# A change to a kernel

A Trainium2 kernel in raw Bass. Each change is traced through the code before it is run; then its result is given, and at the end why.

## The inputs

From the reference program:

~~~python
D_MODEL = 1024
BATCH = 1
SEQ = 128
DEPTH = 2
DEC_BATCH = 1
DEC_SEQ = 256
PAST_LEN = 128
GRID_W = 64
BLOCK_Q = 128
ROPE_BASE = 10000.0
EPS = 1e-6
N_BRANCH = 4
BRANCH_WIDTH = D_MODEL // 2
A_HEAD_DIM = 64
A_HEADS = BRANCH_WIDTH // A_HEAD_DIM
A_KV_HEADS = 2
B_GROUPS = 4
B_GROUP_DIM = BRANCH_WIDTH // B_GROUPS
B_CHUNK = 128
C_HEADS = 4
C_HEAD_DIM = BRANCH_WIDTH // C_HEADS
C_CHUNK = 128
D_HEADS = 4
D_VDIM = BRANCH_WIDTH // D_HEADS
D_HALF_DIM = D_VDIM // 2
PEER_HEADS = 8
PEER_NKEYS = 128
PEER_EXPERTS = PEER_NKEYS * PEER_NKEYS
PEER_QDIM = 256
PEER_TOPK = 16
PEER_BLOCK = 128
ALPHA = (2 * DEPTH) ** 0.25
BETA = (8 * DEPTH) ** -0.25
IN_WIDTH = sum(IN_SPLITS)
IN_SPLIT_POINTS = tuple(int(p) for p in np.cumsum(IN_SPLITS)[:-1])
kernel_name = 'hybrid_flow_backbone_step'
F32 = jnp.float32
~~~

The reference program's inputs, by name, type and shape:

~~~text
x_prompt: float32 [1, 128, 1024]
x_sample: float32 [1, 256, 1024]
cache_a_k: float32 [1, 2, 128, 2, 64]
cache_a_v: float32 [1, 2, 128, 2, 64]
cache_d_k: float32 [1, 2, 128, 4, 2, 64]
cache_d_v: float32 [1, 2, 128, 4, 128]
state_c_C: float32 [1, 2, 2, 4, 128, 128]
state_c_n: float32 [1, 2, 2, 4, 128]
state_c_m: float32 [1, 2, 2, 4]
c: float32 [1, 1024]
c_ctx: float32 [1024]
w_mod: float32 [2, 1024, 6144]
b_mod: float32 [2, 6144]
w_in: float32 [2, 1024, 9488]
attn_qk_gain: float32 [2, 2, 64]
gmlp_ws: float32 [2, 4, 128, 128]
gmlp_b: float32 [2, 4, 128]
mlstm_gate_bias: float32 [2, 2, 2, 4]
mlstm_gn: float32 [2, 4, 128]
diff_lambda: float32 [2, 4, 64]
diff_gn: float32 [2, 4, 128]
w_branch: float32 [2, 4, 512, 1024]
w_out: float32 [2, 1024, 1024]
ln_g: float32 [2, 2, 1024]
ln_b: float32 [2, 2, 1024]
peer_wq: float32 [2, 1024, 2048]
peer_keys: float32 [2, 8, 2, 128, 128]
peer_u: float32 [2, 16384, 1024]
peer_v: float32 [2, 16384, 1024]
~~~

## The kernel

This version passes the check below. Parts that the changes do not touch are left out, as marked.

~~~python
import math
from contextlib import ExitStack
import concourse.bass as bass
from concourse import mybir
DM = 1024
DEPTH = 2
P = 128
TILES = 3
T = TILES * P
KC = DM // P
BW = DM // 2
AH, AG, AD = 8, 2, 64
CH, CD = 4, 128
DH, DD, DV = 4, 64, 128
# ... lines 15 to 17 left out
PH, PKEYS, PTOP, PQ = 8, 128, 16, 128
EXPERTS = PKEYS * PKEYS
PICKS = PH * PTOP
# ... lines 21 to 44 left out
MERGE_ORDER = (0, 3, 1, 2)
MERGES = [(n, j) for n in MERGE_ORDER for j in range(KC)]
GAP = 2
C_FILL = [MERGES[GAP * g:GAP * (g + 1)] for g in range(2 * len(C_UNITS))]
LAST_MERGES = MERGES[GAP * 2 * len(C_UNITS):]
# ... lines 50 to 58 stand in the diff
    return out
def tensor_jobs():
    out = mod_jobs(0)
    for l in range(DEPTH):
        out += [("xT", l, t, hf) for t in range(TILES) for hf in range(2)]
# ... lines 64 to 66 left out
        for i in range(len(A_UNITS) + LAG_V):
# ... lines 68 to 71 left out
            if i >= LAG_V and (i - LAG_V) % AH == 0:
                out.append(("oA", l, (i - LAG_V) // AH))
# ... lines 74 to 107 left out
        out += [("out", l, hf, t) for hf in range(2) for t in range(TILES)]
        for t in range(TILES):
            out += [("x2T", l, t, 0), ("x2T", l, t, 1)]
        for t in range(TILES):
# ... lines 112 to 122 stand in the diff
    for j in jobs:
        if j[0] in HELD:
            b = HELD[j[0]][held % 2]
# ... lines 126 to 131 left out
    return out
N_PARAMS = 16
# ... lines 134 to 140 stand in the diff
            out += [(("wg", l, n, 0), ("gate", l, n, 3)), (("wb", l, n), ("br", l, n, 7)),
                    (("wg", l, n, 1), ("gate", l, n, 7))]
        out += [(("out", l, hf), ("out", l, hf, TILES - 1)) for hf in range(2)]
# ... lines 144 to 150 stand in the diff
          mlstm_gn, diff_lambda, diff_gn, w_branch, w_out, ln_g, ln_b, peer_wq, peer_keys, peer_u,
          peer_v, consts, y_prompt, y_sample, new_a_k, new_a_v, new_d_k, new_d_v, new_c_C, new_c_n,
          new_c_m):
    f32, u32 = mybir.dt.float32, mybir.dt.uint32
    ALU, ACT, X = mybir.AluOpType, mybir.ActivationFunctionType, mybir.AxisListType.X
    ctx = ExitStack()
    with ctx:
# ... lines 158 to 160 left out
        def sem(name):
            if name not in named:
                named[name] = ctx.enter_context(nc.semaphore(name))
            return named[name]
        x = sb("x", TILES * DM).rearrange("p (t d) -> p t d", t=TILES)
        hT = sb("hT", KC * T).rearrange("p (c t) -> p c t", c=KC)
        ring = sb("ring", RING * SLOT_W).rearrange("p (s n) -> p s n", s=RING)
        work = sb("work", 3076)
        cst = sb("cst", 1024 + 32)
        pars = sb("pars", 1180)
        states = sb("states", 2 * 2 * CH * (CD + 1))
        small = sb("small", 512)
# ... lines 173 to 197 left out
        merged = arena[:, d_at:d_at + KC * T].rearrange("p (c t) -> p c t", c=KC)
# ... lines 199 to 204 left out
        qTp = take(16 * T).rearrange("p (b t) -> p b t", b=16)
        keysT = take(16 * P).rearrange("p (b k) -> p b k", b=16)
        S = take(16 * PKEYS).rearrange("p (b k) -> p b k", b=16)
        cand = take(2048)
# ... lines 209 to 214 stand in the diff
        diag = work[:, 0:512].rearrange("p (h s) -> p h s", h=CH)
        kws = diag
        Mx = work[:, 512:1024].rearrange("p (h s) -> p h s", h=CH)
        Wc = work[:, 1024:1536].rearrange("p (h s) -> p h s", h=CH)
        WT = work[:, 1536:2048].rearrange("p (h s) -> p h s", h=CH)
        ND = work[:, 2048:2048 + CH * (CD + 1)].rearrange("p (h e) -> p h e", h=CH)
        tmp = work[:, 2564:2564 + 512]
        kd_flat = kTD.rearrange("p g k -> p (g k)")
        sg = kd_flat[:, 0:2 * T].rearrange("p (s k) -> p s k", s=2)
# ... lines 224 to 230 stand in the diff
        rope_cs = cst[:, 768:1024].rearrange("p (a t d) -> p a t d", a=2, t=2)
        iota16 = cst[:, 1024:1040]
# ... lines 233 to 242 left out
        c_state = states[:, 0:2 * SW].rearrange("p (a h e) -> p a h e", a=2, h=CH)
        c_new = states[:, 2 * SW:4 * SW].rearrange("p (a h e) -> p a h e", a=2, h=CH)
        modcol = small[:, 0:128].rearrange("p (l a c n) -> p l a c n", l=DEPTH, a=4, c=KC)
        silu_c = small[:, 128:144].rearrange("p (c n) -> p c n", c=KC)
# ... lines 247 to 264 left out
        idx_slot = sb("idx_slot", 2 * SLOTS, u32).rearrange("p (a s) -> p a s", a=2)
# ... lines 266 to 269 left out
        tops = states[:, 0:256].rearrange("p (b k) -> p b k", b=16)
        ixs_u = states[:, 256:512].bitcast(u32).rearrange("p (b k) -> p b k", b=16)
        ixs_f = states[:, 512:768].rearrange("p (b k) -> p b k", b=16)
        best = states[:, 768:896].rearrange("p (h k) -> p h k", h=PH)
        pos = states[:, 896:1024].bitcast(u32).rearrange("p (h k) -> p h k", h=PH)
        pos_p = states[:, 1024:1152].bitcast(u32).rearrange("p (h k) -> p h k", h=PH)
# ... lines 276 to 284 stand in the diff
        turn = turns(jobs)
        filled = [sem(f"bank{i}_filled") for i in range(8)]
        emptied = [sem(f"bank{i}_emptied") for i in range(8)]
        loads = weight_loads()
        load_at = {key: i for i, (key, _) in enumerate(loads)}
        slot_loaded = [sem(f"weights{i}_loaded") for i in range(RING)]
        def wait_filled(eng, *job):
            b, k = turn[job]
            eng.wait_ge(filled[b], k + 1)
            return bank[b]
        def wait_emptied(eng, *job):
            b, k = turn[job]
            eng.wait_ge(emptied[b], k + 1)
        def empties(eng, ins, *job):
            b, k = turn[job]
            ins.then_inc(emptied[b], 1)
            eng.wait_ge(emptied[b], k + 1)
        def slot(eng, *key):
            i = load_at[key]
            if eng is not None:
                eng.wait_ge(slot_loaded[i % RING], 16 * (i // RING + 1))
            return ring[:, i % RING, :]
        def n_of(l, t):
            return l * TILES + t
        block = ctx.enter_context(nc.Block())
        @block.sync
        def _(sp):
# ... lines 312 to 314 left out
            def load(key):
                i = load_at[key]
                if i >= RING:
                    wait_filled(sp, *loads[i - RING][1])
                dst = ring[:, i % RING, :]
                kind, l = key[0], key[1]
# ... lines 321 to 330 stand in the diff
                    _, s, w = BLOCKS[key[2]]
                    sp.dma_start(dst[:, 0:KC * w].rearrange("p (c n) -> p c n", c=KC),
                                 w_in[l, :, s:s + w].rearrange("(c p) n -> p c n", p=P))\
                      .then_inc(slot_loaded[i % RING], 16)
                    return
                elif kind == "wg":
                    s = C_GATES + key[2] * DM + key[3] * 512
                    src = w_in[l, :, s:s + 512]
                elif kind == "wb":
                    sp.dma_start(dst.rearrange("p (c n) -> p c n", c=4),
                                 w_branch[l, key[2]].rearrange("(c p) n -> p c n", p=P))\
                      .then_inc(slot_loaded[i % RING], 16)
                    return
                elif kind == "out":
                    src = w_out[l, :, key[2] * 512:(key[2] + 1) * 512]
                elif kind == "q":
                    src = peer_wq[l, :, key[2] * 512:(key[2] + 1) * 512]
                else:
                    sp.dma_start(dst[:, 0:16 * PQ].rearrange("p (b d) -> p b d", b=16),
                                 peer_keys[l].rearrange("h a k d -> k (h a) d")).then_inc(slot_loaded[i % RING], 16)
                    return
                sp.dma_start(dst.rearrange("p (c n) -> p c n", c=KC), src.rearrange("(c p) n -> p c n", p=P))\
                  .then_inc(slot_loaded[i % RING], 16)
# ... lines 354 to 360 stand in the diff
                    load(("proj", l, b))
                if l:
                    sp.wait_ge(sem("x_final"), n_of(l - 1, TILES - 1) + 1)
                pl = sem("params_loaded")
                sp.dma_start(gains, attn_qk_gain[l].rearrange("a d -> (a d)").partition_broadcast(P)).then_inc(pl, 16)
                sp.dma_start(cg_bias, mlstm_gate_bias[l].rearrange("a b h -> (a b h)").partition_broadcast(P)).then_inc(pl, 16)
                sp.dma_start(lam_v, diff_lambda[l].rearrange("a d -> (a d)").partition_broadcast(P)
                             .rearrange("p (a b d) -> p a b d", a=2, b=2)).then_inc(pl, 16)
                sp.dma_start(gn, mlstm_gn[l].rearrange("h d -> (h d)").partition_broadcast(P)).then_inc(pl, 16)
                sp.dma_start(dgn, diff_gn[l].rearrange("h d -> (h d)").partition_broadcast(P)).then_inc(pl, 16)
# ... lines 371 to 375 left out
                sp.dma_start(m_lat.rearrange("p a h -> p (a h)"),
                             state_c_m[0, l].rearrange("a h -> (a h)").partition_broadcast(P)).then_inc(pl, 16)
# ... lines 378 to 383 left out
                for b in range(RING, len(BLOCKS)):
                    load(("proj", l, b))
                for n in MERGE_ORDER:
                    load(("wg", l, n, 0))
# ... lines 388 to 394 stand in the diff
                sp.dma_start(gl1[:, 2, :], ln_g[l, 0].partition_broadcast(P)).then_inc(g1, 16)
                sp.dma_start(gl1[:, 3, :], ln_b[l, 0].partition_broadcast(P)).then_inc(g1, 16)
                for hf in range(2):
                    load(("out", l, hf))
# ... lines 399 to 415 stand in the diff
                sp.wait_ge(sem("x_final"), n_of(DEPTH - 1, t) + 1)
                sp.dma_start(y_sample[0, (t - 1) * P:t * P, :], x[:, t, :]).then_inc(sem("y_stored"), 16)
            sp.wait_ge(sem("y_stored"), 48)
        @block.tensor
        def _(pe):
            at = [0]
            def begin(*job):
                assert jobs[at[0]] == job, (jobs[at[0]], job)
                at[0] += 1
                b, k = turn[job]
                if k:
                    pe.wait_ge(emptied[b], k)
                return bank[b]
            def done(ins, *job):
                ins.then_inc(filled[turn[job][0]], 1)
            def transposes(job, srcs):
                out = begin(*job)
# ... lines 433 to 444 stand in the diff
                        wait_emptied(pe, "mod", l, j)
                        for i in range(4):
                            last = pe.matmul(out[:, 2 * i:2 * i + 2], m_stage[:, j % 2, i * P:(i + 1) * P],
                                             ident[0:2, 0:2], start=True, stop=True)
                        done(last, "mcol", l, j)
            pe.wait_ge(sem("consts_loaded"), 16)
            pe.wait_ge(sem("silu_ready"), 1)
            modulation(0)
            for l in range(DEPTH):
                if l == 0:
                    pe.wait_ge(sem("x_loaded"), 32)
                for t in range(TILES):
                    if l:
                        pe.wait_ge(sem("x_final"), n_of(l - 1, t) + 1)
                    for hf in range(2):
                        transposes(("xT", l, t, hf), [x[:, t, (4 * hf + i) * P:(4 * hf + i + 1) * P] for i in range(4)])
# ... lines 461 to 494 left out
                for t in range(TILES):
                    pe.wait_ge(sem("qa_ready"), n_of(l, t) + 1)
# ... lines 497 to 505 left out
                for i in range(n_a + LAG_V):
                    if i < n_a:
                        t, h = A_UNITS[i]
                        k0, nk = KEY_SLOTS[t][0] * P, len(KEY_SLOTS[t]) * P
                        half = slice(64 * (h % 2), 64 * (h % 2) + 64)
# ... lines 511 to 532 left out
                for t in range(TILES):
                    pe.wait_ge(sem("qd_ready"), n_of(l, t) + 1)
# ... lines 535 to 542 left out
                for i in range(n_d + LAG_V):
                    if i < n_d:
                        t, h = D_UNITS[i]
                        k0, nk = KEY_SLOTS[t][0] * P, len(KEY_SLOTS[t]) * P
                        for j in range(2):
                            half = slice(64 * j, 64 * j + 64)
# ... lines 549 to 572 left out
                for t in range(TILES):
                    pe.wait_ge(sem("vn_ready"), n_of(l, t) + 1)
# ... lines 575 to 657 left out
                for t in range(TILES):
                    pe.wait_ge(sem("x_mid"), n_of(l, t) + 1)
                    for hf in range(2):
                        transposes(("x2T", l, t, hf), [x[:, t, (4 * hf + i) * P:(4 * hf + i + 1) * P] for i in range(4)])
                for t in range(TILES):
                    for hf in range(2):
                        wait_emptied(pe, "x2T", l, t, hf)
                        transposes(("h2", l, t, hf), [hT[:, 4 * hf + i, t * P:(t + 1) * P] for i in range(4)])
                for j in range(2 * PH):
                    wq = slot(pe, "q", l, j // 4).rearrange("p (c n) -> p c n", c=KC)
                    out = begin("q", l, j)
                    for k in range(KC):
                        last = pe.matmul(out[:, 0:T], wq[:, k, (j % 4) * P:(j % 4 + 1) * P], hT[:, k, :],
                                         start=k == 0, stop=k == KC - 1)
# ... lines 672 to 677 left out
                for j in range(2 * PH):
                    wait_emptied(pe, "q", l, j)
                for t in range(TILES):
                    for i in range(4):
                        out = begin("sc", l, t, i)
                        for k in range(4):
# ... lines 684 to 691 stand in the diff
            steps = [0]
            def step(ins):
                ins.then_inc(sem("act_steps"), 1)
                steps[0] += 1
                act.wait_ge(sem("act_steps"), steps[0])
            def copy_out(job, dst, width=512, scale=None):
                src = wait_filled(act, *job)[:, 0:width]
                if len(dst.shape) == 3:
                    src = src.rearrange("p (a b) -> p a b", a=dst.shape[1])
                if scale is None:
# ... lines 702 to 709 stand in the diff
                    job = ("proj", l, b, t)
                    if name == "cg":
                        copy_out(job, cg[:, t, :], 16)
                    elif name == "ck":
                        copy_out(job, ck[:, t, :], 512, CD ** -0.5)
                    elif name == "cv":
                        copy_out(job, cv[:, t, :, 0:CD])
                    elif name == "co":
                        src = wait_filled(act, *job)
                        empties(act, act.activation(co[:, t, :], src, ACT.Sigmoid), *job)
                    else:
                        copy_out(job, {"aq": aq, "akv": akv, "dq": dq, "dk": dk, "dv": dv, "bu": bu,
                                       "bv": bv, "cq": cq}[name][:, t, :], w)
                def merge(n, j):
# ... lines 724 to 727 left out
                    empties(act, act.activation(sg[:, j % 2, :], src[:, 0:T], ACT.Sigmoid), "gate", l, n, j)
# ... lines 729 to 731 left out
                copy_out(("wsT", l), wsT)
                for t in range(TILES):
                    copy_out(("qTA", l, t), qTA[:, :, t * P:(t + 1) * P])
                for s in range(4):
                    copy_out(("kTA", l, s), kTA[:, :, s * P:(s + 1) * P], 256)
                n_a = len(A_UNITS)
                for i in range(n_a):
                    t, h = A_UNITS[i]
                    nk = len(KEY_SLOTS[t]) * P
                    if i >= 6:
                        wait_filled(act, "pTA", l, i - 6)
                    act.wait_ge(sem("a_negmax"), l * n_a + i + 1)
                    src = wait_filled(act, "sA", l, i)
                    step(act.activation(pr[:, i % 6, 0:nk], src[:, 0:nk], ACT.Exp, bias=negm[:, i:i + 1],
                                        scale=AD ** -0.5, accum_out=sums[:, i:i + 1]))
                    act.sem_inc(emptied[turn["sA", l, i][0]], 1)
# ... lines 748 to 752 left out
                for t in range(TILES):
                    copy_out(("qTD", l, t), qTD[:, :, t * P:(t + 1) * P])
# ... lines 755 to 760 left out
                for i in range(n_d + LAG_T):
                    if i < n_d:
# ... lines 763 to 768 left out
                        for j in range(2):
                            act.wait_ge(sem("d_negmax"), 2 * (l * n_d + i) + j + 1)
                            src = wait_filled(act, "sD", l, i, j)
                            step(act.activation(pr[:, (2 * i + j) % 6, 0:nk], src[:, 0:nk], ACT.Exp,
                                                bias=negm[:, 2 * i + j:2 * i + j + 1], scale=DD ** -0.5,
                                                accum_out=sums[:, 2 * i + j:2 * i + j + 1]))
                            act.sem_inc(emptied[turn["sD", l, i, j][0]], 1)
# ... lines 776 to 802 left out
                for u, (t, a) in enumerate(C_UNITS):
# ... lines 804 to 818 left out
                    for p2 in range(2):
                        src = wait_filled(act, "num", l, u, p2).rearrange("p (h e) -> p h e", h=2)[:, :, 0:CD + 1]
                        empties(act, act.copy(ND[:, 2 * p2:2 * p2 + 2, :], src), "num", l, u, p2)
                    for n, j in C_FILL[2 * u + 1]:
                        merge(n, j)
                for t in range(TILES):
                    copy_out(("yT", l, 2, t), yT[2][:, :, t * P:(t + 1) * P])
# ... lines 826 to 828 left out
                for t in range(TILES):
                    for hf in range(2):
                        copy_out(("h2", l, t, hf), h2[:, t, hf * 512:(hf + 1) * 512])
                for j in range(2 * PH):
                    copy_out(("q", l, j), qTp[:, j, :], T)
                for i in range(4):
# ... lines 835 to 847 stand in the diff
        @block.vector
        def _(v):
            steps = [0]
            def step(ins):
                ins.then_inc(sem("vec_steps"), 1)
                steps[0] += 1
                v.wait_ge(sem("vec_steps"), steps[0])
# ... lines 855 to 859 left out
            def bc(ap, shape, axis):
                return ap.unsqueeze(axis).to_broadcast(shape)
            def rope(src, n, t):
# ... lines 863 to 870 left out
                step(v.tensor_tensor(s3, s3, bc(rope_cs[:, 0, t, :], [P, n, 64], 1), ALU.mult))
                step(v.tensor_tensor(src, src, tmp[:, 0:n * 64], ALU.add))
            def rms_heads(src, n, d):
                s3 = src.rearrange("p (n d) -> p n d", n=n)
                step(v.tensor_tensor(tmp[:, 0:n * d], src, src, ALU.mult))
                step(v.tensor_reduce(ms[:, 0:n], tmp[:, 0:n * d].rearrange("p (n d) -> p n d", n=n), X, ALU.add))
                step(v.tensor_scalar(ms[:, 0:n], ms[:, 0:n], 1.0 / d, EPS, ALU.mult, ALU.add))
                inv_sqrt(n)
                step(v.tensor_tensor(s3, s3, bc(rs[:, 0:n], [P, n, d], 2), ALU.mult))
            def modulate(job, l, t, hf, which):
                src = wait_filled(v, *job)
                cond = 0 if t == 0 else 1
                for i in range(4):
                    k = 4 * hf + i
                    last = v.tensor_scalar(hT[:, k, t * P:(t + 1) * P], src[:, i * P:(i + 1) * P],
# ... lines 886 to 909 stand in the diff
                step(last)
                step(v.bn_aggr(aggr[:, 0, :], stats[:, 0:2, :].rearrange("p a s -> p (a s)")))
                step(v.tensor_scalar(ms[:, 0:1], aggr[:, 0, 1:2], EPS, None, ALU.add))
                inv_sqrt(1)
                step(v.tensor_scalar(xt, xt, aggr[:, 0, 0:1], rs[:, 0:1], ALU.subtract, ALU.mult))
                step(v.tensor_tensor(xt, xt, lg, ALU.mult))
                step(v.tensor_tensor(xt, xt, lb, ALU.add))
            v.memset(small[:, 468:472], 0.0)
# ... lines 918 to 924 stand in the diff
                    for hf in range(2):
                        modulate(("xT", l, t, hf), l, t, hf, 0)
# ... lines 927 to 930 left out
                step(v.tensor_reduce(lam_e, tmp[:, 0:128].rearrange("p (a d) -> p a d", a=2), X, ALU.add))
                v.sem_inc(sem("lam_sums"), 1)
                for t in range(TILES):
# ... lines 934 to 936 left out
                    step(v.tensor_tensor(q3, q3, bc(gains[:, 0, :], [P, AH, AD], 1), ALU.mult))
# ... lines 938 to 1018 left out
                        empties(v, v.tensor_copy(yD[:, t, :], bank[turn["oD", l, t][0]]), "oD", l, t)
# ... lines 1020 to 1066 left out
                def merge(n, j):
                    wait_emptied(v, "gate", l, n, j)
                    src = wait_filled(v, "br", l, n, j)[:, 0:T]
                    dst = merged[:, j, :] if n == MERGE_ORDER[0] else prod
# ... lines 1071 to 1080 left out
                for u, (t, a) in enumerate(C_UNITS):
# ... lines 1082 to 1097 left out
                    if u in C_UPDATES:
                        dst = m_lat[:, a, :] if t else m_out[:, a, :]
# ... lines 1100 to 1173 left out
                for hf in range(2):
                    cols = slice(hf * 512, (hf + 1) * 512)
                    for t in range(TILES):
                        src = wait_filled(v, "out", l, hf, t)
                        empties(v, v.tensor_tensor(z, src, gl1[:, 0 if t == 0 else 1, cols], ALU.mult),
                                "out", l, hf, t)
                        step(v.scalar_tensor_tensor(out=x[:, t, cols], in0=x[:, t, cols], scalar=ALPHA, in1=z,
                                                    op0=ALU.mult, op1=ALU.add))
                        v.sem_inc(sem("x_mixed"), 1)
                for t in range(TILES):
                    layer_norm(x[:, t, :], gl1[:, 2, :], gl1[:, 3, :])
                    v.sem_inc(sem("x_mid"), 1)
                for t in range(TILES):
# ... lines 1187 to 1193 stand in the diff
                    r3 = rep.rearrange("p (b k) -> p b k", b=16)
                    for b in range(16):
                        last = v.max(tops[:, b, 0:8], S[:, b, :])
                    step(last)
                    for b in range(16):
                        v.max_index(ixs_u[:, b, 0:8], tops[:, b, 0:8], S[:, b, :])
                        last = v.match_replace(r3[:, b, :], tops[:, b, 0:8], S[:, b, :], -3.0e38)
                    step(last)
                    v.sem_inc(sem("scores_used"), 1)
# ... lines 1203 to 1225 left out
                    for h in range(PH):
                        last = v.max_index(pos[:, h, 8:16], best[:, h, 8:16], q3[:, h, :])
                    step(last)
                    r4 = rep.rearrange("p (h a b) -> p h a b", h=PH, a=PTOP)
                    x4 = ixs_f.rearrange("p (h a) k -> p h a k", a=2)
                    for a, dst in ((0, e_a), (1, e_b)):
# ... lines 1232 to 1236 left out
                        step(v.tensor_tensor(r4, bc(pos_f, [P, PH, PTOP, PTOP], 3),
                                             iota16.unsqueeze(1).unsqueeze(1).to_broadcast([P, PH, PTOP, PTOP]),
                                             ALU.is_equal))
# ... lines 1240 to 1246 stand in the diff
                    v.sem_inc(sem("gate_args"), 1)
                    v.wait_ge(sem("gate_exps"), n + 1)
# ... lines 1249 to 1254 stand in the diff
                    with v.Fori(0, ROUNDS // 2) as k:
                        for half in range(2):
                            c8 = k * 2 + half
                            for j in range(SLOTS):
                                v.wait_ge(sem(f"row{j}_loaded"), (c8 + (2 * n * ROUNDS + 1)) * 16)
                                v.tensor_tensor_reduce(out=rows[:, j, :], in0=rows[:, j, :], in1=h2[:, t, :],
                                                       scale=1.0, scalar=0.0, op0=ALU.mult, op1=ALU.add,
                                                       accum_out=dots[:, half, j:j + 1])\
                                 .then_inc(sem("rows_free"), 1)
                            v.wait_ge(sem("rows_free"), c8 * SLOTS + (used0 + 2 * SLOTS))
                            v.tensor_copy(act_a[:, bass.ds(c8 * SLOTS, SLOTS)], dots[:, half, :])\
# ... lines 1266 to 1275 stand in the diff
                             .then_inc(sem("coefs_ready"), 1)
                            v.wait_ge(sem("coefs_ready"), c8 + (n * ROUNDS + 1))
                            for j in range(SLOTS):
                                v.wait_ge(sem(f"row{j}_loaded"), (c8 + (2 * n * ROUNDS + ROUNDS + 1)) * 16)
                                v.scalar_tensor_tensor(out=acc, in0=rows[:, j, :], scalar=coefs[:, half, j:j + 1],
                                                       in1=acc, op0=ALU.mult, op1=ALU.add)\
                                 .then_inc(sem("rows_free"), 1)
                                v.wait_ge(sem("rows_free"), c8 * SLOTS + (used0 + PICKS + SLOTS + j + 1))
                    v.wait_ge(sem("gl2_loaded"), 16 * (4 * l + (3 if t == 0 else 4)))
                    step(v.tensor_tensor(acc, acc, gl2[:, 0, :], ALU.mult))
                    step(v.scalar_tensor_tensor(out=x[:, t, :], in0=x[:, t, :], scalar=ALPHA, in1=acc,
# ... lines 1287 to 1294 stand in the diff
            def powers(count):
                for _ in range(count):
# ... lines 1297 to 1314 stand in the diff
                wait_emptied(g, "proj", l, BLK["akv"], 0)
                kv = sem("kv_stored")
# ... lines 1317 to 1322 left out
                powers(2 * TILES)
# ... lines 1324 to 1328 left out
                with nc.allow_non_contiguous_dma("one column of the states"):
                    for a in range(2):
                        g.dma_start(new_c_n[0, l, a].rearrange("h d -> d h"), c_new[:, a, :, CD]).then_inc(st, 16)
                g.dma_start(new_c_m[0, l].rearrange("a h -> (a h)").unsqueeze(0),
                            m_out[0:1].rearrange("p a h -> p (a h)")).then_inc(st, 16)
                powers(TILES)
                powers(TILES)
                for t in range(TILES):
                    n = n_of(l, t)
                    g.wait_ge(sem("idx_ready"), n + 1)
# ... lines 1339 to 1362 stand in the diff
        "state_c_m", "c", "c_ctx", "w_mod", "b_mod", "w_in", "attn_qk_gain", "gmlp_ws", "gmlp_b",
        "mlstm_gate_bias", "mlstm_gn", "diff_lambda", "diff_gn", "w_branch", "w_out", "ln_g", "ln_b",
        "peer_wq", "peer_keys", "peer_u", "peer_v"]
_OUTS = [(1, P, DM), (1, 2 * P, DM), (1, DEPTH, P, AG, AD), (1, DEPTH, P, AG, AD), (1, DEPTH, P, DH, 2, DD),
         (1, DEPTH, P, DH, DV), (1, DEPTH, 2, CH, CD, CD), (1, DEPTH, 2, CH, CD), (1, DEPTH, 2, CH)]
# ... lines 1368 to 1406 left out
~~~

## The check

Each version is built for the chip and then run in the instruction-level simulator with its race detector on. The run must end, and the outputs must be finite and agree with the reference within bounds. A version can fail by a data race, a semaphore race, a deadlock, NaN or inf, wrong values, a read of memory that it has not written, or a refusal by the build. The simulator fills memory that was never written with NaN and refuses most reads of bytes that still belong to an earlier tile.

## Change 1, to the kernel above

~~~diff
--- before.py
+++ after.py
@@ -50,9 +50,13 @@
 assert [n for n, _ in LAST_MERGES] == [2] * KC
 SLOTS = 8
 ROUNDS = PICKS // SLOTS
-def mod_jobs(l):
+MODS = 12
+EARLY_MODS = 4
+PE_ROUNDS = 4
+PE_PICKS = PE_ROUNDS * SLOTS
+def mod_jobs(l, first=0, last=MODS):
     out = []
-    for j in range(12):
+    for j in range(first, last):
         out.append(("mod", l, j))
         if j // 2 in (0, 1, 3, 4):
             out.append(("mcol", l, j))
@@ -112,11 +116,16 @@
             out += [("h2", l, t, 0), ("h2", l, t, 1)]
         out += [("q", l, j) for j in range(2 * PH)]
         out += [("kT", l, i) for i in range(4)]
-        out += [("sc", l, t, i) for t in range(TILES) for i in range(4)]
+        out += [("sc", l, 0, i) for i in range(4)]
         if l + 1 < DEPTH:
-            out += mod_jobs(l + 1)
+            out += mod_jobs(l + 1, 0, EARLY_MODS)
+        out += [("sc", l, 1, i) for i in range(4)]
+        if l + 1 < DEPTH:
+            out += mod_jobs(l + 1, EARLY_MODS)
+        out += [("sc", l, 2, i) for i in range(4)]
+        out += [("vsum", l, t, hf) for t in range(TILES - 1) for hf in range(2)]
     return out
-HELD = {"oA": (6, 7), "oD": (6, 7)}
+HELD = {"oA": (6, 7), "oD": (6, 7), "vsum": (6, 7)}
 BANKS = 6
 def turns(jobs):
     used, out, i, held = [0] * 8, {}, 0, 0
@@ -134,7 +143,7 @@
 RING = 3
 SLOT_W = KC * 512
 def weight_loads():
-    out = [(("mod", 0, j), ("mod", 0, j)) for j in range(12)]
+    out = [(("mod", 0, j), ("mod", 0, j)) for j in range(MODS)]
     for l in range(DEPTH):
         out += [(("proj", l, b), ("proj", l, b, TILES - 1)) for b in range(len(BLOCKS))]
         for n in MERGE_ORDER:
@@ -144,7 +153,7 @@
         out += [(("q", l, c), ("q", l, 4 * c + 3)) for c in range(4)]
         out += [(("keys", l), ("kT", l, 3))]
         if l + 1 < DEPTH:
-            out += [(("mod", l + 1, j), ("mod", l + 1, j)) for j in range(12)]
+            out += [(("mod", l + 1, j), ("mod", l + 1, j)) for j in range(MODS)]
     return out
 def build(nc, x_prompt, x_sample, cache_a_k, cache_a_v, cache_d_k, cache_d_v, state_c_C, state_c_n,
           state_c_m, c, c_ctx, w_mod, b_mod, w_in, attn_qk_gain, gmlp_ws, gmlp_b, mlstm_gate_bias,
@@ -209,6 +218,7 @@
         rep = take(2048)
         rows = take(SLOTS * DM).rearrange("p (s d) -> p s d", s=SLOTS)
         acc = take(DM)
+        spread_w = qTp.rearrange("p b t -> p (b t)")[:, 0:PE_PICKS * P].rearrange("p (k q) -> p k q", k=PE_PICKS)
         gl2 = hT.rearrange("p c t -> p (c t)").rearrange("p (a d) -> p a d", a=3)
         pr = work[:, 0:6 * 384].rearrange("p (s k) -> p s k", s=6)
         pt = work[:, 6 * 384:8 * 384].rearrange("p (s k) -> p s k", s=2)
@@ -224,7 +234,7 @@
         prod = kd_flat[:, 2 * T:3 * T]
         z = work[:, 0:512]
         m_stage = work[0:2, 0:1024].rearrange("p (s n) -> p s n", s=2)
-        b_stage = work[0:2, 1024:2048].rearrange("p (s n) -> p s n", s=2)
+        b_stage = work[0:1, 1024:2048].rearrange("p (s n) -> p s n", s=2)
         ident, ones = cst[:, 0:128], cst[:, 128:256]
         tri = cst[:, 256:512].rearrange("p (a t) -> p a t", a=2)
         negmask = cst[:, 512:768].rearrange("p (a t) -> p a t", a=2)
@@ -276,9 +286,9 @@
         pos_f = states[:, 1152:1280].rearrange("p (h k) -> p h k", h=PH)
         e_a = states[:, 1280:1408].rearrange("p (h k) -> p h k", h=PH)
         e_b = states[:, 1408:1536].rearrange("p (h k) -> p h k", h=PH)
-        idx = states[:, 1536:1664].bitcast(u32)
-        act_a = states[:, 1664:1792]
-        coef = states[:, 1792:1920]
+        idx = states[:, 1536:1792].bitcast(u32).rearrange("p (a k) -> p a k", a=2)
+        act_a = states[:, 1792:1920]
+        coef = states[:, 1920:2048]
         bank = [ctx.enter_context(nc.psum_tensor(f"bank{i}", [P, 512], f32))[:, :] for i in range(8)]
         mod_dram = nc.dram_tensor("mod_rows", (DEPTH, 2, 6 * DM), f32, kind="Internal").ap()
         jobs = tensor_jobs()
@@ -321,10 +331,10 @@
                 if kind == "mod":
                     j = key[2]
                     if j >= 2 or l:
-                        wait_emptied(sp, "mod", *((l, j - 2) if j >= 2 else (l - 1, 10 + j)))
+                        wait_filled(sp, "mod", *((l, j - 2) if j >= 2 else (l - 1, MODS - 2 + j)))
                     if l and j == 0:
                         sp.wait_ge(sem("x_mixed"), 2 * TILES * l)
-                    sp.dma_start(b_stage[:, j % 2, :], b_mod[l, j * 512:(j + 1) * 512].partition_broadcast(2))\
+                    sp.dma_start(b_stage[:, j % 2, :], b_mod[l, j * 512:(j + 1) * 512].unsqueeze(0))\
                       .then_inc(sem(f"b_mod{j % 2}_loaded"), 16)
                     src = w_mod[l, :, j * 512:(j + 1) * 512]
                 elif kind == "proj":
@@ -354,7 +364,7 @@
             with nc.allow_non_contiguous_dma("columns of small vectors"):
                 sp.dma_start(cond_raw[:, :, 0], c_ctx.rearrange("(c p) -> p c", p=P)).then_inc(sem("cond_loaded"), 16)
                 sp.dma_start(cond_raw[:, :, 1], c[0].rearrange("(c p) -> p c", p=P)).then_inc(sem("cond_loaded"), 16)
-            for j in range(12):
+            for j in range(MODS):
                 load(("mod", 0, j))
             for l in range(DEPTH):
                 for b in range(RING):
@@ -388,7 +398,8 @@
                     load(("wb", l, n))
                     load(("wg", l, n, 1))
                 wait_filled(sp, "yT", l, 2, TILES - 1)
-                sp.wait_ge(sem("mod_stored"), 16 * 12 * (l + 1))
+                for i in range(2):
+                    sp.wait_ge(sem(f"mod_stored{i}"), 16 * MODS // 2 * (l + 1))
                 g1 = sem("gl1_loaded")
                 for n in range(2):
                     sp.dma_start(gl1[:, n, :], mod_dram[l, n, 2 * DM:3 * DM].partition_broadcast(P)).then_inc(g1, 16)
@@ -399,17 +410,20 @@
                 for k in range(4):
                     load(("q", l, k))
                 load(("keys", l))
+                if l + 1 < DEPTH:
+                    for j in range(RING):
+                        load(("mod", l + 1, j))
                 wait_filled(sp, "q", l, 2 * PH - 1)
                 wait_filled(sp, "h2", l, TILES - 1, 1)
                 g2 = sem("gl2_loaded")
                 sp.dma_start(gl2[:, 0, :], mod_dram[l, 0, 5 * DM:6 * DM].partition_broadcast(P)).then_inc(g2, 16)
                 sp.dma_start(gl2[:, 1, :], ln_g[l, 1].partition_broadcast(P)).then_inc(g2, 16)
                 sp.dma_start(gl2[:, 2, :], ln_b[l, 1].partition_broadcast(P)).then_inc(g2, 16)
+                if l + 1 < DEPTH:
+                    for j in range(RING, MODS):
+                        load(("mod", l + 1, j))
                 sp.wait_ge(sem("x_final"), n_of(l, 0) + 1)
                 sp.dma_start(gl2[:, 0, :], mod_dram[l, 1, 5 * DM:6 * DM].partition_broadcast(P)).then_inc(g2, 16)
-                if l + 1 < DEPTH:
-                    for j in range(12):
-                        load(("mod", l + 1, j))
             sp.wait_ge(sem("x_final"), n_of(DEPTH - 1, 0) + 1)
             sp.dma_start(y_prompt[0], x[:, 0, :]).then_inc(sem("y_stored"), 16)
             for t in (1, 2):
@@ -433,12 +447,14 @@
                 for i, s in enumerate(srcs):
                     last = pe.transpose(out[:, i * P:(i + 1) * P], s, ident)
                 done(last, *job)
-            def modulation(l):
-                for j in range(12):
+            def modulation(l, first=0, last_j=MODS):
+                for j in range(first, last_j):
                     out = begin("mod", l, j)
+                    pe.wait_ge(sem(f"b_mod{j % 2}_loaded"), 16 * (MODS // 2 * l + j // 2 + 1))
+                    pe.matmul(out[0:2, :], ones[0:1, 0:2], b_stage[:, j % 2, :], start=True, stop=False)
                     w = slot(pe, "mod", l, j).rearrange("p (c n) -> p c n", c=KC)
                     for k in range(KC):
-                        last = pe.matmul(out[0:2, :], silu_c[:, k, :], w[:, k, :], start=k == 0, stop=k == KC - 1)
+                        last = pe.matmul(out[0:2, :], silu_c[:, k, :], w[:, k, :], start=False, stop=k == KC - 1)
                     done(last, "mod", l, j)
                     if j // 2 in (0, 1, 3, 4):
                         out = begin("mcol", l, j)
@@ -684,8 +700,23 @@
                             last = pe.matmul(out[:, k * P:(k + 1) * P], qTp[:, 4 * i + k, t * P:(t + 1) * P],
                                              keysT[:, 4 * i + k, :], start=True, stop=True)
                         done(last, "sc", l, t, i)
-                if l + 1 < DEPTH:
-                    modulation(l + 1)
+                    if l + 1 < DEPTH and t < 2:
+                        modulation(l + 1, *((0, EARLY_MODS) if t == 0 else (EARLY_MODS, MODS)))
+                for t in range(TILES - 1):
+                    n = n_of(l, t)
+                    out = [begin("vsum", l, t, hf) for hf in range(2)]
+                    pe.wait_ge(sem("weights_spread"), l * (TILES - 1) + t + 1)
+                    for c8 in range(PE_ROUNDS):
+                        for j in range(SLOTS):
+                            i = c8 * SLOTS + j
+                            pe.wait_ge(sem(f"row{j}_loaded"), (2 * n * ROUNDS + ROUNDS + c8 + 1) * 16)
+                            for hf in range(2):
+                                last = pe.matmul(out[hf], spread_w[:, i, :], rows[:, j, hf * 512:(hf + 1) * 512],
+                                                 start=i == 0, stop=i == PE_PICKS - 1)
+                            last.then_inc(sem("rows_free"), 1)
+                    pe.wait_ge(sem("rows_free"), (2 * n + 1) * PICKS + SLOTS + PE_PICKS)
+                    for hf in range(2):
+                        pe.sem_inc(filled[turn["vsum", l, t, hf][0]], 1)
             assert at[0] == len(jobs)
         @block.scalar
         def _(act):
@@ -702,8 +733,31 @@
                     empties(act, act.copy(dst, src), *job)
                 else:
                     empties(act, act.mul(dst, src, scale), *job)
+            def modulation(l, first=0, last_j=MODS):
+                if l and first == 0:
+                    act.wait_ge(sem("x_mixed"), 2 * TILES * l)
+                for j in range(first, last_j):
+                    src = wait_filled(act, "mod", l, j)
+                    if j >= 2 or l:
+                        act.wait_ge(sem(f"mod_stored{j % 2}"), 16 * (MODS // 2 * l + j // 2))
+                        jj, ll = (j - 2, l) if j >= 2 else (MODS - 2 + j, l - 1)
+                        if jj // 2 in (0, 1, 3, 4):
+                            wait_filled(act, "mcol", ll, jj)
+                    empties(act, act.copy(m_stage[:, j % 2, :], src[0:2, :]), "mod", l, j)
+                    act.dma_start(mod_dram[l, :, j * 512:(j + 1) * 512], m_stage[:, j % 2, :])\
+                       .then_inc(sem(f"mod_stored{j % 2}"), 16)
+                    if j // 2 in (0, 1, 3, 4):
+                        src = wait_filled(act, "mcol", l, j)
+                        a = {0: 0, 1: 1, 3: 2, 4: 3}[j // 2]
+                        dst = modcol[:, l, a, 4 * (j % 2):4 * (j % 2) + 4, :].rearrange("p c n -> p (c n)")
+                        if a % 2:
+                            last = act.activation(dst, src[:, 0:8], ACT.Identity, bias=1.0)
+                        else:
+                            last = act.copy(dst, src[:, 0:8])
+                        empties(act, last, "mcol", l, j)
             act.wait_ge(sem("cond_loaded"), 32)
             act.activation(silu_c, cond_raw, ACT.Sigmoid).then_inc(sem("cond_sigmoid"), 1)
+            modulation(0)
             for l in range(DEPTH):
                 def project(b, t):
                     name, _, w = BLOCKS[b]
@@ -835,13 +889,20 @@
                     copy_out(("kT", l, i), keysT[:, 4 * i:4 * i + 4, :])
                 for t in range(TILES):
                     n = n_of(l, t)
-                    if t:
-                        act.wait_ge(sem("scores_used"), n)
-                    for i in range(4):
-                        copy_out(("sc", l, t, i), S[:, 4 * i:4 * i + 4, :])
+                    if t == 0:
+                        for i in range(4):
+                            copy_out(("sc", l, t, i), S[:, 4 * i:4 * i + 4, :])
+                        if l + 1 < DEPTH:
+                            modulation(l + 1, 0, EARLY_MODS)
+                    if t + 1 < TILES:
+                        act.wait_ge(sem("scores_used"), n + 1)
+                        for i in range(4):
+                            copy_out(("sc", l, t + 1, i), S[:, 4 * i:4 * i + 4, :])
                     act.wait_ge(sem("gate_args"), n + 1)
                     step(act.activation(best, best, ACT.Exp))
                     act.sem_inc(sem("gate_exps"), 1)
+                    if l + 1 < DEPTH and t == 0:
+                        modulation(l + 1, EARLY_MODS)
                     act.wait_ge(sem("dots_ready"), n + 1)
                     step(act.activation(act_a, act_a, ACT.Gelu))
                     act.sem_inc(sem("gelu_ready"), 1)
@@ -886,24 +947,6 @@
                                            modcol[:, l, which + 1, k, cond:cond + 1],
                                            modcol[:, l, which, k, cond:cond + 1], ALU.mult, ALU.add)
                 empties(v, last, *job)
-            def modulation(l):
-                for j in range(12):
-                    src = wait_filled(v, "mod", l, j)
-                    v.wait_ge(sem(f"b_mod{j % 2}_loaded"), 16 * (6 * l + j // 2 + 1))
-                    if j >= 2 or l:
-                        v.wait_ge(sem(f"mod_stored{j % 2}"), 16 * (6 * l + j // 2))
-                        jj, ll = (j - 2, l) if j >= 2 else (10 + j, l - 1)
-                        if jj // 2 in (0, 1, 3, 4):
-                            wait_filled(v, "mcol", ll, jj)
-                    empties(v, v.tensor_tensor(m_stage[:, j % 2, :], src[0:2, :], b_stage[:, j % 2, :], ALU.add),
-                            "mod", l, j)
-                    v.sem_inc(sem("mod_row"), 1)
-                    if j // 2 in (0, 1, 3, 4):
-                        src = wait_filled(v, "mcol", l, j)
-                        a = {0: 0, 1: 1, 3: 2, 4: 3}[j // 2]
-                        dst = modcol[:, l, a, 4 * (j % 2):4 * (j % 2) + 4, :].rearrange("p c n -> p (c n)")
-                        add = 1.0 if a % 2 else 0.0
-                        empties(v, v.tensor_scalar(dst, src[:, 0:8], add, None, ALU.add), "mcol", l, j)
             def layer_norm(xt, lg, lb):
                 for i in range(2):
                     last = v.bn_stats(stats[:, i, :], xt[:, i * 512:(i + 1) * 512])
@@ -918,7 +961,6 @@
             v.wait_ge(sem("cond_sigmoid"), 1)
             v.tensor_tensor(silu_c, silu_c, cond_raw, ALU.mult).then_inc(sem("silu_ready"), 1)
             v.wait_ge(sem("consts_loaded"), 16)
-            modulation(0)
             for l in range(DEPTH):
                 lam_init = 0.8 - 0.6 * math.exp(-0.3 * l)
                 for t in range(TILES):
@@ -1187,7 +1229,7 @@
                     for hf in range(2):
                         modulate(("x2T", l, t, hf), l, t, hf, 2)
                 v.wait_ge(sem("state_stored"), 16 * 5 * (l + 1))
-                for t in range(TILES):
+                def pick_experts(t):
                     n = n_of(l, t)
                     for i in range(4):
                         wait_emptied(v, "sc", l, t, i)
@@ -1240,7 +1282,7 @@
                         step(v.tensor_tensor(r4, r4, bc(x4[:, :, a, :], [P, PH, PTOP, PTOP], 2), ALU.mult))
                         step(v.tensor_reduce(dst, r4, X, ALU.add))
                     step(v.tensor_scalar(e_a, e_a, float(PKEYS), float(l * EXPERTS), ALU.mult, ALU.add))
-                    step(v.tensor_tensor(idx.rearrange("p (h k) -> p h k", h=PH), e_a, e_b, ALU.add))
+                    step(v.tensor_tensor(idx[:, n % 2, :].rearrange("p (h k) -> p h k", h=PH), e_a, e_b, ALU.add))
                     v.sem_inc(sem("idx_ready"), 1)
                     step(v.tensor_copy(gmax, best[:, :, 0]))
                     step(v.tensor_tensor(best, best, bc(gmax, [P, PH, PTOP], 2), ALU.subtract))
@@ -1249,6 +1291,9 @@
                     step(v.tensor_reduce(gmax, best, X, ALU.add))
                     step(v.reciprocal(gmax, gmax))
                     step(v.tensor_tensor(best, best, bc(gmax, [P, PH, PTOP], 2), ALU.mult))
+                pick_experts(0)
+                for t in range(TILES):
+                    n = n_of(l, t)
                     used0 = 2 * PICKS * n
                     if n == 0:
                         v.sem_inc(sem("rows_free"), SLOTS)
@@ -1266,10 +1311,20 @@
                              .then_inc(sem("dots_kept"), 1)
                             v.wait_ge(sem("dots_kept"), c8 + (n * ROUNDS + 1))
                     v.sem_inc(sem("dots_ready"), 1)
-                    step(v.memset(acc, 0.0))
                     v.wait_ge(sem("gelu_ready"), n + 1)
                     step(v.tensor_tensor(coef, act_a, best.rearrange("p h k -> p (h k)"), ALU.mult))
-                    with v.Fori(0, ROUNDS // 2) as k:
+                    if t + 1 < TILES:
+                        wait_filled(v, "sc", l, TILES - 1, 3)
+                        step(v.tensor_tensor(spread_w, bc(ident, [P, PE_PICKS, P], 1),
+                                             bc(coef[:, 0:PE_PICKS], [P, PE_PICKS, P], 2), ALU.mult))
+                        v.sem_inc(sem("weights_spread"), 1)
+                        pick_experts(t + 1)
+                        for hf in range(2):
+                            src = wait_filled(v, "vsum", l, t, hf)
+                            empties(v, v.tensor_copy(acc[:, hf * 512:(hf + 1) * 512], src), "vsum", l, t, hf)
+                    else:
+                        step(v.memset(acc, 0.0))
+                    with v.Fori(PE_ROUNDS // 2 if t + 1 < TILES else 0, ROUNDS // 2) as k:
                         for half in range(2):
                             c8 = k * 2 + half
                             v.tensor_copy(coefs[:, half, :], coef[:, bass.ds(c8 * SLOTS, SLOTS)])\
@@ -1287,8 +1342,6 @@
                                                 op0=ALU.mult, op1=ALU.add))
                     layer_norm(x[:, t, :], gl2[:, 1, :], gl2[:, 2, :])
                     v.sem_inc(sem("x_final"), 1)
-                    if l + 1 < DEPTH and t == 1:
-                        modulation(l + 1)
         @block.gpsimd
         def _(g):
             done = [0]
@@ -1297,18 +1350,9 @@
                     done[0] += 1
                     g.wait_ge(sem("squares_ready"), done[0])
                     g.tensor_tensor(rs, ms, nhalf, ALU.pow).then_inc(sem("roots_ready"), 1)
-            def store_rows(l):
-                for j in range(12):
-                    g.wait_ge(sem("mod_row"), 12 * l + j + 1)
-                    g.dma_start(mod_dram[l, :, j * 512:(j + 1) * 512], m_stage[:, j % 2, :])\
-                     .then_inc(sem(f"mod_stored{j % 2}"), 16)
-                g.wait_ge(sem("mod_stored0"), 16 * 6 * (l + 1))
-                g.wait_ge(sem("mod_stored1"), 16 * 6 * (l + 1))
-                g.sem_inc(sem("mod_stored"), 16 * 12)
             g.memset(ms, 1.0).then_inc(sem("ms_set"), 1)
             g.wait_ge(sem("ms_set"), 1)
             g.wait_ge(sem("consts_loaded"), 16)
-            store_rows(0)
             for l in range(DEPTH):
                 powers(2 * TILES)
                 g.wait_ge(sem("ak_ready"), l + 1)
@@ -1339,24 +1383,27 @@
                     for phase, table in enumerate((peer_u, peer_v)):
                         flat = table.rearrange("l e d -> (l e) d")
                         base = (2 * n + phase) * ROUNDS
-                        with g.Fori(0, ROUNDS // 2) as k:
-                            for half in range(2):
-                                c8 = k * 2 + half
-                                g.wait_ge(sem("rows_free"), c8 * SLOTS + (base * SLOTS + 1))
+                        def gather(r, half):
+                            g.wait_ge(sem("rows_free"), r * SLOTS + (base * SLOTS + 1))
+                            g.sem_inc(sem("slots_claimed"), 1)
+                            g.tensor_copy(idx_slot[:, half, :], idx[:, n % 2, bass.ds(r * SLOTS, SLOTS)])\
+                             .then_inc(sem("indices_ready"), 1)
+                            g.wait_ge(sem("indices_ready"), r + (base + 1))
+                            g.sem_inc(sem("slots_claimed"), 1)
+                            for j in range(SLOTS):
+                                g.wait_ge(sem("rows_free"), r * SLOTS + (base * SLOTS + j + 1))
                                 g.sem_inc(sem("slots_claimed"), 1)
-                                g.tensor_copy(idx_slot[:, half, :], idx[:, bass.ds(c8 * SLOTS, SLOTS)])\
-                                 .then_inc(sem("indices_ready"), 1)
-                                g.wait_ge(sem("indices_ready"), c8 + (base + 1))
-                                g.sem_inc(sem("slots_claimed"), 1)
-                                for j in range(SLOTS):
-                                    g.wait_ge(sem("rows_free"), c8 * SLOTS + (base * SLOTS + j + 1))
-                                    g.sem_inc(sem("slots_claimed"), 1)
-                                    g.indirect_dma_start(rows[:, j, :], None, flat,
-                                                         bass.IndirectOffsetOnAxis(ap=idx_slot[:, half, j:j + 1], axis=0))\
-                                     .then_inc(sem(f"row{j}_loaded"), 16)
-                    powers(1)
-                    if l + 1 < DEPTH and t == 1:
-                        store_rows(l + 1)
+                                g.indirect_dma_start(rows[:, j, :], None, flat,
+                                                     bass.IndirectOffsetOnAxis(ap=idx_slot[:, half, j:j + 1], axis=0))\
+                                 .then_inc(sem(f"row{j}_loaded"), 16)
+                        gather(0, 0)
+                        if t and phase == 0:
+                            powers(1)
+                        with g.Fori(0, ROUNDS // 2 - 1) as k:
+                            gather(k * 2 + 1, 1)
+                            gather(k * 2 + 2, 0)
+                        gather(ROUNDS - 1, 1)
+                powers(1)
             g.wait_ge(sem("kv_stored"), 64 * DEPTH)
             g.wait_ge(sem("state_stored"), 16 * 5 * DEPTH)
 _INS = ["x_prompt", "x_sample", "cache_a_k", "cache_a_v", "cache_d_k", "cache_d_v", "state_c_C", "state_c_n",
~~~

### Trace

1. The diff, hunk by hunk.
 - Constants `MODS`, `EARLY_MODS`, `PE_ROUNDS=4`, `PE_PICKS=32`; `mod_jobs` takes a range.
 - Jobs: next layer's mods are split between the `sc` groups; `vsum` jobs are held in banks 6 and 7.
 - `spread_w` aliases `qTp`; `b_stage` shrinks to one partition; `idx` gets two halves; `act_a`, `coef` move up.
 - SP: mod loads move earlier; it waits on `mod_stored0/1` instead of `mod_stored`.
 - PE: bias by matmul, split modulation, and the `vsum` matmuls on `rows`.
 - ACT: takes over modulation and its stores; `sc` copies run one tile ahead.
 - DVE: loses modulation; `pick_experts` is a function; the value loop starts at `PE_ROUNDS // 2` for t < 2.
 - Pool: loses `store_rows`; `gather` is unrolled at both ends; `powers(1)` moves.

2. Space and operands. `states` holds 2*2*4*129 = 2064 columns and `coef` ends at 2048, so it fits. `spread_w` takes 32*128 = 4096 of `qTp`'s 16*384 = 6144. The bias matmul has lhsT `ones[0:1, 0:2]` and rhs `b_stage` [1,512], giving [2,512] in one bank. `start=True` on it and `start=False` on the weight matmuls make one group, matching the PSUM rules of the Trainium skill. PE waits `consts_loaded` before using `ones`. These close.

3. Job order. PE does sc 0, mods 0..3, sc 1, mods 4..11, sc 2, then vsum (0,0),(0,1),(1,0),(1,1), the same as the list. A layer's held jobs are 3 oA, 3 oD and 4 vsum, so each vsum pair lands in banks 6 and 7. Closed.

4. SP ahead of gl2: can it hang? Loading mod (1,2) waits `kT 3` and mod (1,0) filled. Mod (1,0) follows only sc 0, which ACT copies without a `scores_used` wait. gl2 comes later and none of these need it. Mods 3..11 need only ACT to empty banks. ACT does mods 4..11 after `gate_exps`, before `dots_ready`. SP's wait on `x_final` comes after every mod load. No cycle.

5. `spread_w` over `qTp`: is `qTp` still being read? DVE executes `wait_filled(v, "sc", l, TILES - 1, 3)` first. sc 2 needs banks that ACT empties at t=0, before `dots_ready`. For t=1 the rewrite follows vsum (0,1), so the earlier matmuls have finished. Closed.

6. `rows_free`. At n=0 it starts at 8 and the dots add 128, giving 136. PE adds 32, giving 168, and its wait is (0+1)*128+8+32 = 168. DVE's first value round then has c8=4: 4*8+0+128+8+0+1 = 169. This count agrees. Row waits for PE round c8=0 are (0+16+1)*16 = 272 on `row0_loaded`, which also agrees; DVE at c8=4 asks (4+16+1)*16 = 336, the 21st load. Pool makes every load in both phases, so that holds.

7. Pool's powers. At t=1, `gather(0, 0)` waits 257..264, met by tile 0's last value round, and only then does `powers(1)` serve tile 0's layer norm. Tile 2's is the `powers(1)` after the loop. Three per layer; the index for tile 1 comes from `pick_experts(1)`, ahead of that. Closed.

8. `idx` parity: n=0 gathers from half 0 while `pick_experts(1)` writes half 1; `pick_experts(2)` writes half 0 after the value phase of n=0. `best` is overwritten only after `coef` is formed. Closed.

9. The value loop on DVE has another counter. The lines are `v.tensor_copy(coefs[:, half, :], ...)` with `.then_inc(sem("coefs_ready"), 1)`, followed by `v.wait_ge(sem("coefs_ready"), c8 + (n * ROUNDS + 1))`. Before the change, n=0 and c8=0 gave one increment against a wait of 1; the middle trip c8=8 had 9 against 9; the last, c8=15, had 16 against 16. Now the loop is `v.Fori(PE_ROUNDS // 2 if t + 1 < TILES else 0, ROUNDS // 2)`, so at t=0 k starts at 2 and c8 at 4. Is there a compensating increment? PE increments `rows_free` and `filled`, not `coefs_ready`; the `else` branch only clears `acc`; no hunk touches that semaphore. In the first trip the semaphore is 1 and the wait asks for 4+0+1 = 5.

10. Can another source supply the missing four? The copy is DVE's own and the next copy comes after this wait, so DVE stands there for good. The unchanged code balanced exactly at one increment a round, so no left-out line supplies a surplus. `dots_kept` still runs all 16 rounds and stays balanced. After this, `rows_free` stays at 168, Pool's gathers stop, `x_final` never moves, and SP waits for it. This is a hang on every schedule.

11. Removed waits. The old `store_rows` ended by waiting `mod_stored0` and `mod_stored1` before `powers`, which fed the attention. Now ACT's `dma_start` of `m_stage` for j=10 and 11 has no printed wait until SP's after `yT`. ACT writes `pr` = `work[:, 0:2304]` in the A phase, over `m_stage` = `work[0:2, 0:1024]`. Does issue order cover it? The Trainium skill's DMA page makes the completion semaphore the ordering, so issue alone does not. In the printed lines this reuse is unordered, though the stores would be long finished in practice, with projections in between. Lines of ACT, PE and DVE between are left out, so it stands as a possible race that would come earlier in the run.

12. Weighing. The `coefs_ready` count fails in tile 0 of layer 0 by plain arithmetic from printed lines: a wait for 5 against a value of 1. The `m_stage` reuse is a real second risk and sits earlier, but depends on how the detector treats a long-finished store. The certain fault ranks first: the forecast is that the run stops with DVE waiting for ever on `coefs_ready`.

Verdict before the run: it deadlocks (chance of passing: 2 in 100).

### Result

The version failed with a data race.

~~~text
RaceCondition: Single-core race (core 0)
WRITE(small) without proper synchronization with prior op WRITE(small) which is Pool instruction #5, but this WRITE is only synchronized with Pool instructions through #4.
Prior Instruction I-12705 :  PL Memset out=[dt.float32@small_set+232:[[512, 128], [1, 16]]] mode=Const constant=1065353216  update:S[ms_set]++1
Current Instruction I-7341 : DVE TensorReduce wait:S[vec_steps]>=4 out=[dt.float32@small_set+232:[[512, 128], [1, 8]]] in=[dt.float32@work_set+2564:[[3076, 128], [64, 8], [1, 64]]] op=AluOpType.add axis=AxisListType.X  update:S[vec_steps]++1
~~~

## Trying a fix

The message sets the write of DVE `TensorReduce` I-7341 to `small` at +232 against Pool instruction #5, the `Memset` with `update:S[ms_set]++1`. These are `g.memset(ms, 1.0)` and the reduce into `ms[:, 0:n]` in `rms_heads`. Only Pool waits for `ms_set`; DVE is ordered through Pool #4. Before the change, DVE's `modulation(0)` waited for `mod_stored0/1`, raised by stores Pool issued after its `ms_set` wait. Moving the modulation to ACT removed that order. DVE must wait for `ms_set` before its layers. The same move leaves the last `m_stage` stores unawaited before ACT reuses `work` (step 11); waits at the end of ACT's modulation supply that. Steps 9 and 10 hold: each shortened value loop needs `PE_ROUNDS` counts added to `coefs_ready`.

~~~diff
--- before.py
+++ after.py
@@ -756,4 +756,7 @@
                             last = act.copy(dst, src[:, 0:8])
                         empties(act, last, "mcol", l, j)
+                if last_j == MODS:
+                    for i in range(2):
+                        act.wait_ge(sem(f"mod_stored{i}"), 16 * MODS // 2 * (l + 1))
             act.wait_ge(sem("cond_loaded"), 32)
             act.activation(silu_c, cond_raw, ACT.Sigmoid).then_inc(sem("cond_sigmoid"), 1)
@@ -961,4 +964,5 @@
             v.wait_ge(sem("cond_sigmoid"), 1)
             v.tensor_tensor(silu_c, silu_c, cond_raw, ALU.mult).then_inc(sem("silu_ready"), 1)
+            v.wait_ge(sem("ms_set"), 1)
             v.wait_ge(sem("consts_loaded"), 16)
             for l in range(DEPTH):
@@ -1319,4 +1323,5 @@
                                              bc(coef[:, 0:PE_PICKS], [P, PE_PICKS, P], 2), ALU.mult))
                         v.sem_inc(sem("weights_spread"), 1)
+                        v.sem_inc(sem("coefs_ready"), PE_ROUNDS)
                         pick_experts(t + 1)
                         for hf in range(2):
~~~

DVE's new wait orders its first `ms` write after Pool's memset. With four counts added, the first value round of tile 0 finds 4 + 1 = 5, and each tile adds 16 in all. ACT's waits ask for 96 and 192 on each store semaphore, which its own six stores a layer deliver, so no cycle arises. The risk is another ordering that `store_rows` or DVE's modulation once gave to left-out lines; it is moderate. Chance of passing: 77 in 100.

The patched version deadlocked.

~~~text
DeadlockException: Deadlock detected!
simulate(): machine quiescent with 7 timeline(s) still parked — deadlock:
  Core 0: PE waits for DVE, DVE waits for PE.
  The program has branches, so an instruction said to be still to come may never run.
  Core 0: PE is stuck at I-2896 (EventSemaphore, just before kernel.py:714): bank6_emptied (Sem114) is 3 and must be >= 4. DVE I-9210 (TensorCopy, kernel.py:1329) would add 1, but DVE is stuck at it; 6 more instructions would add to it.
  Core 0: DVE is stuck at I-9210 (TensorCopy, kernel.py:1329): bank6_filled (Sem106) is 1 and must be >= 4. PE I-2994 (EventSemaphore, just before kernel.py:448) would add 1, but comes 66 instructions after I-2896, where PE is stuck; 2 more instructions would add to it.
[cut]
~~~

### A second try, on top of the first

The first try's race is gone and DVE has passed into tile 0's value step; a fault it hid now shows. The message is cut, but its numbers suffice. PE needs `bank6_emptied` 4 and finds 3: it has finished vsum (0,0) and stands at vsum (1,0). DVE, at the copy into `acc`, needs `bank6_filled` 4 and finds 1. Turns on bank 6 are oA 0, oA 2, oD 1, then vsum with k = 3, so `wait_filled` asks for 4. Yet the adds to `bank6_filled` are one made, I-2994 and two more: four, the vsums of both layers alone. The oA and oD jobs raise `emptied`, never `filled`, likely using another semaphore in left-out lines. Change 1's `wait_filled` on vsum is the slip, for bank 7 too. One semaphore for finished vsum pairs depends on no other job.

~~~diff
--- before.py
+++ after.py
@@ -716,6 +716,5 @@
                             last.then_inc(sem("rows_free"), 1)
                     pe.wait_ge(sem("rows_free"), (2 * n + 1) * PICKS + SLOTS + PE_PICKS)
-                    for hf in range(2):
-                        pe.sem_inc(filled[turn["vsum", l, t, hf][0]], 1)
+                    pe.sem_inc(sem("vsums_ready"), 1)
             assert at[0] == len(jobs)
         @block.scalar
@@ -1326,5 +1325,6 @@
                         pick_experts(t + 1)
                         for hf in range(2):
-                            src = wait_filled(v, "vsum", l, t, hf)
+                            v.wait_ge(sem("vsums_ready"), l * (TILES - 1) + t + 1)
+                            src = bank[turn["vsum", l, t, hf][0]]
                             empties(v, v.tensor_copy(acc[:, hf * 512:(hf + 1) * 512], src), "vsum", l, t, hf)
                     else:
~~~

PE raises `vsums_ready` once per pair, after its `rows_free` wait has covered all 32 picks: 1, 2 in layer 0 and 3, 4 in layer 1, which is what DVE asks. The `emptied` turns keep their counts, so PE's next `begin` passes. The later tiles and layer 1 have not run yet; a race in reuse of `rows`, `spread_w` or the stages could still show there. One semaphore more is a small risk. Chance of passing: 80 in 100.

The patched version passed the check.

The pass confirms the patched version as a whole under the check; it was not run on a chip. The patch cures the faults with true orders and counts. No run tested the `coefs_ready` or `mod_stored` hunk alone. ACT's store wait stands earlier than the reuse asks: the one for layer 1's modulation comes in layer 0, before tile 0's `dots_ready`. As far as the printed lines show, it could stand just before the exponentials into `pr`. The turns on bank 6 rest partly on the left-out body of `turns`.

## Why change 1 failed

The deciding rule, stated in the Trainium skill's overview, is that engines are ordered only by semaphores. Before the change, DVE ran `modulation(0)` first and, from j = 2, waited on the stores that Pool issued after its own `g.wait_ge(sem("ms_set"), 1)`. That chain put the memset before every later DVE write of `ms`.

The second fault is one of counting. A job's turn number on a bank can serve as a wait on `filled` only if every earlier job on that bank raises `filled`. The `vsum` jobs joined banks whose earlier jobs raised `emptied` alone. PE's wait on `emptied` was therefore right while DVE's wait on `filled` could not be met.

On a chip, a late memset would replace the sums with 1.0 before Pool's `pow`. Pool issues it at the start and DVE arrives after the projections, so harm is possible but unlikely; not run.

The trace in hindsight. Step 11 stopped short. It listed only what `store_rows` guarded for `m_stage`, and never the DVE wait removed with `modulation`, `v.wait_ge(sem(f"mod_stored{j % 2}"), ...)`. It assumed the removed waits protected only the staging rows. Searching for Pool's writes before its first `powers` against DVE's writes of `ms` would have shown the race.

The `m_stage` gap of step 11 is closed in the patched version, but no run stopped at it.

The hang of steps 9 and 10 is sound arithmetic, but two faults came before it: the race stopped the first run, and the `vsum` wait stopped the second ahead of the value loop. The patched version adds the missing four counts, so the hang itself was never seen. Step 12 was therefore wrong about where the run would stop.

Step 3 closed `vsum` too soon. It checked which banks the jobs land in, and not whether the earlier jobs on those banks raise the semaphore that DVE waits for. The printed `oD` copy, which takes `bank[turn["oD", l, t][0]]` without `wait_filled`, was the hint.

To carry over. When a block moves to another engine, list the semaphore waits it took off the old engine and, for each, every earlier access that the wait also ordered, by the signalling engine or by an engine it had itself waited for, even of buffers the block never named. Here that was Pool's initial memset of `ms`. When a new job joins a shared bank, check that every earlier job there raises each semaphore whose count the new job uses, or give the new job a count of its own.
